# A change to a kernel

A Trainium2 kernel in raw Bass. Each change is traced through the code before it is run; then its result is given, and at the end why.

## The inputs

From the reference program:

~~~python
D_MODEL = 1024
BATCH = 1
SEQ = 1024
DEPTH = 2
GRID_W = 64
CTX_LEN = 256
EPS = 1e-6
Q_BLOCK = 128
ROPE_THETA = 10000.0
F32 = jnp.float32
POOL_WINDOWS = (2, 4, 8, 16)
POOL_GROUP = D_MODEL // 8
POOL_WIDTH = POOL_GROUP * len(POOL_WINDOWS)
DIFF_HEADS = 4
DIFF_HEAD_DIM = 64
DIFF_V_DIM = 2 * DIFF_HEAD_DIM
DIFF_QK_WIDTH = DIFF_HEADS * 2 * DIFF_HEAD_DIM
DIFF_WIDTH = DIFF_HEADS * DIFF_V_DIM
AB_IN_WIDTH = POOL_WIDTH + 2 * DIFF_QK_WIDTH + DIFF_WIDTH
AB_OUT_WIDTH = POOL_WIDTH + DIFF_WIDTH
MLA_HEADS = 16
MLA_NOPE = 64
MLA_ROPE = 32
MLA_QK = MLA_NOPE + MLA_ROPE
MLA_V = 64
MLA_Q_RANK = 384
MLA_KV_RANK = 256
FFN_HIDDEN = -(-(8 * D_MODEL) // (3 * 256)) * 256
N_AB = (DEPTH + 1) // 2
N_MLA = DEPTH // 2
kernel_name = "hybrid_pool_diffattn_mla_prefix_dit"
~~~

The reference program's inputs, by name, type and shape:

~~~text
x: float32 [1, 1024, 1024]
c: float32 [1, 1024]
ctx: float32 [1, 256, 1024]
c_ctx: float32 [1024]
mod_w: float32 [2, 1024, 6144]
mod_b: float32 [2, 6144]
norm_mix_g: float32 [2, 1024]
norm_ffn_g: float32 [2, 1024]
ffn_w_gate: float32 [2, 1024, 2816]
ffn_w_up: float32 [2, 1024, 2816]
ffn_w_down: float32 [2, 2816, 1024]
ab_w_in: float32 [1, 1024, 2048]
ab_w_out: float32 [1, 1024, 1024]
pool_w: float32 [1, 4, 128, 128]
pool_scale: float32 [1, 512]
diff_q_norm_g: float32 [1, 64]
diff_k_norm_g: float32 [1, 64]
diff_lam_q1: float32 [1, 64]
diff_lam_k1: float32 [1, 64]
diff_lam_q2: float32 [1, 64]
diff_lam_k2: float32 [1, 64]
diff_subln_g: float32 [1, 128]
mla_w_dq: float32 [1, 1024, 384]
mla_q_lat_g: float32 [1, 384]
mla_w_uq: float32 [1, 384, 1536]
mla_w_dkv: float32 [1, 1024, 288]
mla_kv_lat_g: float32 [1, 256]
mla_w_ukv: float32 [1, 256, 2048]
mla_q_norm_g: float32 [1, 96]
mla_k_norm_g: float32 [1, 96]
mla_w_out: float32 [1, 1024, 1024]
~~~

## The kernel

This version passes the check below. Parts that the changes do not touch are left out, as marked.

~~~python
from contextlib import ExitStack
import numpy as np
import concourse.bass as bass
from concourse import mybir
F32 = mybir.dt.float32
F32R = mybir.dt.float32r
ALU = mybir.AluOpType
ACT = mybir.ActivationFunctionType
AX = mybir.AxisListType
D = 1024
KT = D // 128
LAT, CTX = 1024, 256
T = LAT + CTX
# ... lines 14 to 18 left out
HEADS1, NOPE, ROPE, VD1 = 16, 64, 32, 64
QK1 = NOPE + ROPE
# ... lines 21 to 26 left out
BANK = 512
# ... lines 28 to 33 left out
    at = 0
# ... lines 35 to 57 left out
class Env:
# ... lines 59 to 61 left out
    def sbuf(self, ctx):
        return lambda name, shape, dt: ctx.enter_context(self.nc.sbuf_tensor(name, shape, dt))
    def phase(self, ctx):
# ... lines 65 to 67 left out
        def sem(name):
            self.live.append(self.nc.alloc_semaphore(name=name))
            return self.live[-1]
        return self.sbuf(ctx), sem
# ... lines 72 to 76 left out
def load_block(e, sp, p, i, j, src):
    sp.wait_ge(e.split_done, p.number(i, j) + 1)
    s = p.slots[j]
    sp.dma_start(e.raw[:, s, 0:src.shape[1]], src).then_inc(e.raw_full[s], 16)
# ... lines 81 to 98 left out
def products(nc, out, pairs):
    n = 3 * len(pairs)
    at = 0
    for sh, sl, mh, ml in pairs:
        for a, b in ((sh, mh), (sh, ml), (sl, mh)):
            last = nc.tensor.matmul(out, a, b, start=at == 0, stop=at == n - 1)
            at += 1
    return last
# ... lines 107 to 109 left out
def attention0(e, qs, ks, vs, P, p1, pt, o_sb, sq, tmp, ahi, alo, pooled, mixp, w_out):
    nc, S = e.nc, e.scratch
    N, PT, RING_P, SHARE = 10 * HEADS0, 6, 6, LAT // 2
    PAIR_COUNT, PERIODS = 5 * HEADS0, 10 * HEADS0 + 12
    first_unit = [sum(len(PAIRS0[y % 5]) for y in range(J)) for J in range(PAIR_COUNT + 1)]
    with ExitStack() as ctx:
        sb, sem = e.phase(ctx)
# ... lines 117 to 120 left out
        s = {x: sem("a0_" + x) for x in ("qk0", "qk1", "v0", "v1", "lat0", "lat1", "ctx", "top0", "top1", "topc", "n0", "n1", "e0", "e1",
# ... lines 122 to 133 left out
        def unit(J, k):
# ... lines 135 to 165 left out
        with nc.Block() as block:
            @block.sync
            def _(sp):
                def values(h):
                    if h >= 2:
                        sp.wait_ge(s["pv"], 21 * (h - 1))
                    sp.dma_start(vs[:, h % 2, :, :].rearrange("p t v -> p (t v)"), S["v0"][h, :, :]).then_inc(s[f"v{h % 2}"], 16)
# ... lines 173 to 192 left out
            def _(pe):
                def arrived(h):
# ... lines 195 to 197 left out
                    else:
                        pe.wait_ge(s[f"qk{h % 2}"], 192 * ((h + h % 2) // 2))
# ... lines 200 to 288 left out
            def _(act):
                def exps(n, m):
                    h, q = divmod(n, 10)
                    a = 0 if q < 8 else LAT
                    if m == 0:
# ... lines 294 to 296 left out
                        src, dst = e.ps[:, M0 + a:M0 + T], P[:, n % RING_P, a:T]
                        total = s0[:, h % 2, q:q + 1]
                    else:
# ... lines 300 to 304 left out
                        src, dst = e.ps[:, M1 - CTX:M1 + LAT - a], p1[n % 2][:, 0:T - a]
                        total = s1[:, n % 2:n % 2 + 1]
                    nc.scalar.activation(dst, src, ACT.Exp, bias=nb[:, n % 4, m:m + 1], accum_out=total).then_inc(s[f"e{m}"], 1)
# ... lines 308 to 350 left out
            def _(dve):
# ... lines 352 to 355 left out
                def context_top(n):
                    dve.wait_ge(s["ctx"], n + 1)
                    src = e.ps[:, CB:CB + 2 * CTX].rearrange("p (m k) -> p m k", m=2)
                    if n % 10 < 8:
                        nc.vector.tensor_reduce(mx[:, n % 4, :, 1], src, AX.X, ALU.max).then_inc(s["topc"], 1)
                    else:
                        nc.vector.tensor_reduce(nb[:, n % 4, :], src, AX.X, ALU.max, negate=True).then_inc(s["n0"], 1)
# ... lines 363 to 434 left out
            def _(pool):
                def combine(n):
# ... lines 437 to 442 left out
                    nc.gpsimd.tensor_tensor(P[:, slot, LAT:T], P[:, slot, LAT:T], p1[x][:, 0:CTX], ALU.add).then_inc(s["comb"], 1)
# ... lines 444 to 463 left out
    for at, a, n in POOL_SEGS:
        sp.dma_start(u[:, g, at:at + n], e.scratch["u0"][g, :, a:a + n]).then_inc(e.pool_in[g], 16)
def pool_mixer(e, ahi, alo, residual, x_dram, pooled, parts, weights):
# ... lines 467 to 470 left out
    with ExitStack() as ctx:
        sb, sem = e.phase(ctx)
        s = {x: sem("pm_" + x) for x in ("zero", "minus", "scaled", "sum", "src", "y", "hi", "lo", "x")}
# ... lines 474 to 477 left out
        with nc.Block() as block:
# ... lines 479 to 486 left out
            def _(pool):
                for a, b in POOL_PADS:
                    nc.gpsimd.memset(u[:, G - 1, a:b], 0.0).then_inc(s["zero"], 1)
            @block.vector
            def _(dve):
# ... lines 492 to 500 left out
                for g, w in enumerate(WINDOWS):
                    src, m = u[:, g, :], 1
                    a, b = 0, W
                    dve.wait_ge(e.pool_in[g], 16 * len(POOL_SEGS))
                    if g == G - 1:
                        dve.wait_ge(s["zero"], 3)
                    if g >= 2:
                        dve.wait_ge(s["y"], 3 * (g - 1))
                    while m < w:
                        dst = parts[2 * (g % 2) + m.bit_length() % 2]
# ... lines 511 to 516 left out
                        src, m = dst, 2 * m
                    if g == 0:
                        dve.wait_ge(e.pool_edge, 16)
                    for at, t, n in POOL_SEGS:
                        for x, y in ((at, 0), (at + n - PAD, PAD)):
                            nc.vector.tensor_tensor(src[:, x:x + PAD], src[:, x:x + PAD], edge[:, g, y:y + PAD],
                                                    ALU.mult).then_inc(s["src"], 1)
# ... lines 524 to 528 left out
            def _(pe):
# ... lines 530 to 539 left out
                for g in range(G):
                    pe.wait_ge(s["scaled"], g + 1)
                    pe.wait_ge(s["src"], 4 * g + 4)
# ... lines 543 to 560 left out
def heads1(e, cqh, cql, ckh, ckl, krt, ssb, spare):
    nc, S = e.nc, e.scratch
    KQ, KK = Q_RANK // 128, KV_RANK // 128
    NQ = HEADS1 * QK1
    OUTS = 4
# ... lines 566 to 569 left out
        at, taken = taken, taken + n
# ... lines 571 to 577 left out
    at = (TT + 1) * ROPE
    krot = e.squares[:, at:at + TT * ROPE].rearrange("p (t f) -> p t f", f=ROPE)
    with ExitStack() as ctx:
        sb, sem = e.phase(ctx)
# ... lines 582 to 586 left out
        at = e.ahead_at + 16 * NQ
# ... lines 588 to 594 left out
        s = {x: sem("h1_" + x) for x in (
            "cons", "whi", "wlo", "tab", "pre", "sw", "rc", "prep", "unitq", "unitk", "unitv", "sqq", "sqk", "ssq", "ssk",
            "sdq", "sdk", "rq", "rk", "rkr", "qs", "ks", "ra", "qrot", "kr", "turn", "hi", "lo", "vhi", "vlo")}
        wfull = [sem(f"h1_wfull{x}") for x in range(7)]
        stored = [sem(f"h1_stored{x}") for x in range(OUTS)]
        vstored = [sem(f"h1_vstored{x}") for x in range(2)]
        QB, KB, VBANK, TB = 0, 3 * BANK, (5 * BANK, 2 * BANK), 6 * BANK
        WORDER = (("q", 0), ("k", 0), ("q", 1), ("k", 1), ("q", 2), ("k", 2), ("k", 3))
        def raw(x):
            kind, n = WORDER[x]
            rows = KQ if kind == "q" else KK
            return qn[:, x % 4, 0:rows * BANK].rearrange("p (k f) -> p k f", f=BANK)
# ... lines 607 to 622 left out
        with nc.Block() as block:
            @block.sync
            def _(sp):
                sp.dma_start(tk, e.dram["rope_tab"]).then_inc(s["cons"], 16)
                sp.dma_start(gr, e.dram["rope_g"]).then_inc(s["cons"], 16)
                for x, (kind, n) in enumerate(WORDER):
                    if x < 2:
                        continue
                    if x >= 4:
                        sp.wait_ge(s["wlo"], x - 3)
                    src = e.dram["w_uq" if kind == "q" else "w_ukv"]
                    sp.dma_start(raw(x), src[n, :, :, :]).then_inc(wfull[x], 16)
                e.clear_old(sp)
                def store_turn(t, u):
                    n = turn_number(t, u)
                    if n is None:
                        return
                    which, g = turn_source(n)
                    dst = S[which + "1"]
# ... lines 642 to 649 stand in the diff
                    sp.wait_ge(s["vlo"], n + 1)
                    for x, buf in enumerate((vh, vl)):
                        sp.dma_start(S["v1"][x, t, :, half * BANK:(half + 1) * BANK], buf[:, n % 2, :].bitcast(F32))\
                          .then_inc(vstored[n % 2], 16)
                for t in range(TT + 2):
                    for u in range(8):
                        store_turn(t, u)
                        if t < TT and u in (4, 6):
                            store_v(t, u // 6)
                for x in range(OUTS):
                    sp.wait_ge(stored[x], 32 * (TURNS // OUTS))
# ... lines 661 to 663 left out
            def _(pool):
                pool.wait_ge(s["cons"], 32)
                nc.gpsimd.tensor_scalar(gr[:, 0, :], gr[:, 0, :], QK1 ** -0.5, 1.0, ALU.mult, ALU.mult).then_inc(s["tab"], 1)
                pool.wait_ge(s["tab"], 1)
                for x, (dst, n) in enumerate(((tq, QT), (tk, TT))):
                    nc.gpsimd.tensor_tensor(dst, tk[:, 0:n, :], gr[:, x:x + 1, :].broadcast_to([128, n, 2 * ROPE]),
# ... lines 670 to 677 left out
                def wide(ap):
                    return ap.rearrange("p (o f) -> p o f", o=1).broadcast_to([128, HEADS1, ap.shape[1]])
                def rope_q(t):
                    x = qn[:, t % 4, :].rearrange("p (h d) -> p h d", d=QK1)
                    pool.wait_ge(s["qs"], 2 * t + 2)
                    if t:
                        pool.wait_ge(s["qrot"], t)
                    nc.gpsimd.tensor_tensor(ra, x[:, :, NOPE:QK1], wide(tq[:, t, 0:32]), ALU.mult).then_inc(s["ra"], 1)
                    nc.gpsimd.tensor_tensor(rb[:, :, 0:16], x[:, :, NOPE + 16:QK1], wide(tq[:, t, 32:48]), ALU.mult)\
# ... lines 687 to 690 left out
                    nc.gpsimd.tensor_tensor(x[:, :, NOPE:QK1], ra, rb, ALU.add).then_inc(s["qrot"], 1)
# ... lines 692 to 704 left out
            def _(pe):
# ... lines 706 to 708 left out
                def query(t, n):
                    if t == 0:
                        pe.wait_ge(s["wlo"], split_at("q", n))
                    elif n == 0:
                        pe.wait_ge(s["qs"], 2 * t)
# ... lines 714 to 716 left out
                def key(t, n):
                    if t == 0:
                        pe.wait_ge(s["wlo"], split_at("k", n))
                    elif n == 0:
                        pe.wait_ge(s["ks"], t)
                    project(e.ps[:, KB + n * BANK:KB + (n + 1) * BANK], t, ckh, ckl, wkh, wkl, n, KK).then_inc(s["unitk"], 1)
                def value(t, n):
# ... lines 724 to 727 left out
                    if n == 1:
                        pe.wait_ge(s["qs"], 2 * min(t + 1, QT))
# ... lines 730 to 732 left out
                def turn(t, u):
# ... lines 734 to 737 left out
                    src = (qn, kn)[which == "k"]
                    if n % 8 == 0:
                        pe.wait_ge(s["qrot" if which == "q" else "kr"], 2 * g + 2)
                        pe.wait_ge(s["qs" if which == "q" else "ks"], 4 * g + 4 if which == "q" else 2 * g + 2)
                    if turn_before(n) is not None:
                        pe.wait_ge(s["lo"], turn_before(n) + 1)
                    if n >= WIDE:
                        pe.wait_ge(s["qs"], 2 * QT)
                    bank = turn_bank(n)
# ... lines 747 to 770 left out
            def _(act):
# ... lines 772 to 774 left out
                def high(t, u):
# ... lines 776 to 780 left out
                    if n >= OUTS:
                        act.wait_ge(stored[n % OUTS], 32 * (n // OUTS))
# ... lines 783 to 796 left out
                def root_q(t):
# ... lines 798 to 800 left out
                    nc.scalar.activation(sdq, ssq, ACT.Sqrt, bias=epsq[:, t:t + 1], scale=1.0 / QK1).then_inc(s["sdq"], 1)
                def root_k(t):
# ... lines 803 to 805 left out
                    nc.scalar.activation(sdk, ssk, ACT.Sqrt, bias=epsk[:, t:t + 1], scale=1.0 / QK1).then_inc(s["sdk"], 1)
# ... lines 807 to 836 left out
            def _(dve):
# ... lines 838 to 863 left out
                def scale_q(t, half):
                    if half == 0:
                        dve.wait_ge(s["sdq"], t + 1)
                        if t:
                            dve.wait_ge(s["qs"], 2 * t)
# ... lines 869 to 873 left out
                    nc.vector.tensor_tensor(qn[:, t % 4, cols].rearrange("p (h d) -> p h d", d=QK1),
                                            e.ps[:, QB + cols.start:QB + cols.stop].rearrange("p (h d) -> p h d", d=QK1),
                                            rq[:, 8 * half:8 * half + 8].rearrange("p (h o) -> p h o", o=1)
                                            .broadcast_to([128, HEADS1 // 2, QK1]), ALU.mult).then_inc(s["qs"], 1)
                def scale_k(t):
                    dve.wait_ge(s["sdk"], t + 1)
                    if t >= 2:
                        dve.wait_ge(s["kr"], t - 1)
                        dve.wait_ge(s["ks"], t - 1)
# ... lines 883 to 887 left out
                    nc.vector.tensor_tensor(kn[:, t % 4, :].rearrange("p (h d) -> p h d", d=QK1)[:, :, 0:NOPE],
                                            e.ps[:, KB:KB + 2 * BANK].rearrange("p (h d) -> p h d", d=NOPE),
                                            rk[:, t % 2, :].rearrange("p (h o) -> p h o", o=1).broadcast_to([128, HEADS1, NOPE]),
                                            ALU.mult).then_inc(s["ks"], 1)
# ... lines 892 to 907 left out
                nc.vector.tensor_scalar(ssr, ssr, 1.0 / QK1, EPS, ALU.mult, ALU.add).then_inc(s["pre"], 1)
# ... lines 909 to 937 left out
                        value_low(t, 1)
                    low(t, 7)
def attention1(e, oh, ol, residual, mixp, w_out, ring_at):
    nc, S = e.nc, e.scratch
    with ExitStack() as ctx:
        sb, sem = e.phase(ctx)
        qs = nc.alloc_sbuf_tensor_at("a1_q", [128, 2, 2, LAT], F32R, offset=ring_at)
        ks = nc.alloc_sbuf_tensor_at("a1_k", [128, 2, 2, T], F32R, offset=ring_at + 16 * LAT)
        vs = sb("a1_v", [128, 2, TT, 3 * VD1], F32R)
        p = sb("a1_p", [128, 2, LAT], F32)
        ph, pl = sb("a1_ph", [128, 2, LAT], F32R), sb("a1_pl", [128, 2, LAT], F32R)
# ... lines 949 to 955 stand in the diff
        AUX = MAXES + 2
        UNITS = {1: range(0, 3), 2: range(3, 6), 3: range(6, 9), 4: range(9, 12), 5: range(12, 15), 6: range(15, 18),
                 7: range(18, 20), 8: range(20, 22)}
        def unit(u):
            return (u // 2, u % 2) if u < 16 else (2 * (u - 16), 2)
        def walk(eng, step):
            def head(h, par, tiles, more=True):
                for kk in range(KS):
                    step(h, par, tiles, kk, more)
            head(0, 0, (0, None))
            with each(eng, HEADS1 // 2 - 1) as i:
                head(i * 2 + 1, 1, (i, i))
                head(i * 2 + 2, 0, (i + 1, i))
            head(HEADS1 - 1, 1, (HEADS1 // 2 - 1,) * 2, False)
        with nc.Block() as block:
            @block.sync
            def _(sp):
                free_at_start(sp, [(s["qk0"], 32), (s["auxr"], 2), (s["exp"], 8), (s["pv"], 2), (s["raw"], 1),
                                   (s["whole"], 1), (s["ohi"], 1), (s["out"], 1), (s["neg"], 1)])
# ... lines 975 to 988 stand in the diff
                        sp.dma_start(vs[:, par, :, at:at + VD1].bitcast(F32),
                                     S["v1"][x, :, :, bass.ds(h * VD1, VD1)].rearrange("t p v -> p t v"))\
                          .then_inc(s[f"v{par}"], 16)
                load(0, 0, True)
                load(1, 1, True)
                for k in range(KT):
                    sp.dma_start(residual[:, k, :], S["h"][k, :, :]).then_inc(s["x"], 16)
                with each(sp, HEADS1 // 2 - 1) as i:
                    load(i * 2 + 2, 0, False)
                    load(i * 2 + 3, 1, False)
                sp.wait_ge(s["st"], 2 * KS * HEADS1)
                for N in range(RING):
                    load_block(e, sp, mixp, 0, N, w_out[N, :, :])
                sp.wait_ge(s["x"], 16 * KT)
                e.clear_old(sp)
            @block.tensor
            def _(pe):
                def aux(g, par, u, first=False):
                    bank = XB + (u % 2) * BANK
                    if first:
                        bank = (XB, XB + BANK, OB, OB + BANK)[u % 4]
                    if u == 0:
# ... lines 1011 to 1017 stand in the diff
                            pe.wait_ge(s["unit"], 1)
                    if not first:
                        pe.wait_ge(s["auxr"], g * AUX + u + 1)
                    elif u >= 4:
                        pe.wait_ge(s["auxr"], u - 1)
                    if u >= MAXES:
                        for x in range(4):
                            q = (u - MAXES) * 4 + x
                            last = nc.tensor.matmul(e.ps[:, bank + x * 128:bank + (x + 1) * 128],
                                                    neg[:, q:q + 1].broadcast_to([128, 128]), ident[:], start=True, stop=True)
                    elif u < 16:
                        q, c = unit(u)
                        last = nc.tensor.matmul(e.ps[:, bank:bank + BANK], qs[0:QK1, par, 0, q * 128:(q + 1) * 128],
                                                ks[0:QK1, par, 0, c * BANK:(c + 1) * BANK], start=True, stop=True)
                    else:
                        for x in range(2):
                            q = unit(u)[0] + x
                            last = nc.tensor.matmul(e.ps[:, bank + x * CTX:bank + (x + 1) * CTX],
                                                    qs[0:QK1, par, 0, q * 128:(q + 1) * 128],
                                                    ks[0:QK1, par, 0, LAT:T], start=True, stop=True)
# ... lines 1038 to 1050 stand in the diff
                        pe.wait_ge(s[f"v{par}"], (h - par) * 16 + 32)
                        pe.wait_ge(s["raw"], h + 1)
                    vone, vl = vs[:, par, kk, 0:2 * VD1], vs[:, par, kk, 2 * VD1:3 * VD1]
                    pe.wait_ge(s["pl"], k * 2 + x + 1)
                    h_, l_ = ph[:, kk % 2, a:a + BANK], pl[:, kk % 2, a:a + BANK]
                    o = OB + a
                    nc.tensor.matmul(e.ps[:, o:o + BANK], vone, h_, start=kk == 0, stop=False)
                    nc.tensor.matmul(e.ps[0:VD1, o:o + BANK], vl, h_, start=False, stop=False)
                    last = nc.tensor.matmul(e.ps[:, o:o + BANK], vone, l_, start=False, stop=kk == KS - 1)
                    if x == 1:
# ... lines 1061 to 1083 stand in the diff
            @block.vector
            def _(dve):
                def read_aux(g, par, u, first=False):
                    bank = (XB, XB + BANK, OB, OB + BANK)[u % 4] if first else XB + (u % 2) * BANK
# ... lines 1088 to 1095 stand in the diff
                        nc.vector.tensor_reduce(top[:, q:q + 1, c], e.ps[:, bank:bank + BANK], AX.X, ALU.max).then_inc(s["auxr"], 1)
                    else:
                        nc.vector.tensor_reduce(top[:, q:q + 2, c], e.ps[:, bank:bank + BANK].rearrange("p (q k) -> p q k", k=CTX),
                                                AX.X, ALU.max).then_inc(s["auxr"], 1)
                    if u == MAXES - 1:
                        dve.wait_ge(s["auxr"], g * AUX + MAXES + 2)
                        nc.vector.tensor_reduce(neg[:, :], top[:, :, :], AX.X, ALU.max, negate=True).then_inc(s["neg"], 1)
                def step(h, par, tiles, kk, more):
                    if tiles[1] is not None and kk < QT:
                        recip(h - 1, kk)
                    if tiles[1] is not None and kk == QT:
                        divide(h - 1, 1 - par)
                    if more:
                        for u in UNITS.get(kk, ()):
                            if u == 0:
                                dve.wait_ge(s["neg"], h + 2)
                            read_aux(h + 1, 1 - par, u)
                    if kk == QT + 1 and tiles[1] is not None:
# ... lines 1114 to 1128 left out
                nc.vector.tensor_copy(ident[:], e.ident[:]).then_inc(s["unit"], 1)
                for u in range(AUX):
                    read_aux(0, 0, u, True)
                walk(dve, step)
                for x in range(QT):
                    recip(HEADS1 - 1, x)
                divide(HEADS1 - 1, 1)
                low(HEADS1 - 1, 1, HEADS1 // 2 - 1)
                dve.wait_ge(s["out"], HEADS1 + 1)
            @block.scalar
            def _(act):
                def step(h, par, tiles, kk, more):
                    k = h * KS + kk
                    for x in range(2):
                        act.wait_ge(s["st"], k * 2 + x + 1)
                        if x == 0:
                            act.wait_ge(s["pv"], k + 1)
                        c = slice(x * BANK, (x + 1) * BANK)
                        b = e.ps[:, (kk % 2) * 2 * BANK + x * BANK:(kk % 2) * 2 * BANK + (x + 1) * BANK]
                        nc.scalar.activation(ph[:, kk % 2, c], b, ACT.Exp).then_inc(s["exp"], 1)
                        nc.scalar.activation(p[:, kk % 2, c], b, ACT.Exp).then_inc(s["exp"], 1)
                    if kk == 0 and tiles[1] is not None:
                        copy_out(h - 1)
                    if kk == QT and tiles[1] is not None:
                        high(h - 1, 1 - par, tiles[1])
                def copy_out(g):
                    act.wait_ge(s["pv"], g * KS + KS + 2)
# ... lines 1156 to 1158 left out
                    act.wait_ge(s["whole"], g + 2)
                    nc.scalar.activation(place(oh, par, tile), whole[64 * par:64 * par + 64, :], ACT.Copy).then_inc(s["ohi"], 1)
                walk(act, step)
                copy_out(HEADS1 - 1)
                high(HEADS1 - 1, 1, HEADS1 // 2 - 1)
            @block.gpsimd
            def _(pool):
                def step(h, par, tiles, kk, more):
                    k = h * KS + kk
                    for x in range(2):
                        pool.wait_ge(s["exp"], k * 4 + 2 * x + 2 + 8)
# ... lines 1170 to 1185 stand in the diff
def krb_sq(krt, sq):
    return sq[:, 0:TT * ROPE].rearrange("p (t f) -> p t f", f=ROPE)
def partial(nc, out, pairs, k0, k1):
    n = len(pairs)
    for k in range(k0, k1):
        sh, sl, mh, ml = pairs[k]
        for x, (a, b) in enumerate(((sh, mh), (sh, ml), (sl, mh))):
            last = nc.tensor.matmul(out, a, b, start=k == 0 and x == 0, stop=k == n - 1 and x == 2)
    return last
def mixer_ffn(e, name, stream, h, hi, lo, n_tok, w_out, w_ffn, layer, hidden, latents=None, out=None, mixp=None, split=0):
    nc = e.nc
# ... lines 1197 to 1204 left out
    first = Piece(stream, slots(16, 4), 1)
# ... lines 1206 to 1214 left out
    with ExitStack() as ctx:
        sb, sem = e.phase(ctx)
# ... lines 1217 to 1243 left out
        s = {x: sem(f"{name}_{x}") for x in ("chunk", "res", "sq", "add", "sum", "rms", "rstd", "bc", "tmp", "nhi", "nwhole",
                                              "lo0", "lo1", "gate", "silu", "up", "prod", "hi", "lo", "down", "out", "vdone", "cond",
                                              "conds", "modb")}
        if not latents:
            s.update({x: sem(f"{name}_{x}") for x in ("half_hi", "half", "wsum", "product", "first", "gadd", "gsilu", "uadd", "uprod",
                                                      "tsum", "thi", "t3lo", "t2lo", "t1hi", "t1lo", "t4hi", "t4lo")})
        vfull = [sem(f"{name}_vfull{y}") for y in range(ROWS)]
        if latents:
            e.ahead = nc.alloc_sbuf_tensor_at("h1_qn", [128, 4, NQ1], F32, offset=e.ahead_at)
            t = {x: sem(f"{name}_t_{x}") for x in ("sq", "acc", "sum", "rms", "rstd", "bc", "tmp", "nhi", "nwhole", "lo0", "lo1",
# ... lines 1254 to 1260 left out
            tot, part = sg, hm
            TB = 6 * BANK
        else:
            stored = sem(f"{name}_stored")
# ... lines 1265 to 1284 left out
        def bank(J):
# ... lines 1286 to 1317 left out
        with nc.Block() as block:
            @block.sync
            def _(sp):
# ... lines 1321 to 1352 left out
                else:
                    sp.wait_ge(e.split_done, first.number(0, 3) + 1 + RING)
# ... lines 1355 to 1362 left out
                if latents:
# ... lines 1364 to 1370 left out
                    for x, w in enumerate(("w_uq", "w_ukv")):
                        src = e.dram[w][0, :, :, :].rearrange("p k f -> p (k f)")
                        sp.dma_start(e.ahead[:, x, 0:src.shape[1]], src).then_inc(e.pre_w[x], 16)
# ... lines 1374 to 1381 left out
            def _(pool):
# ... lines 1383 to 1420 left out
                def combine(i, x, dst, a, b, op):
                    nc.gpsimd.tensor_tensor(dst, a, b, op).then_inc(s["wsum"], 1)
                    pool.wait_ge(s["wsum"], i * 8 + x + 1)
                def arrived(i, j, p=mid):
                    pool.wait_ge(e.raw_full[p.slots[j]], p.filled(0 if p is end else i, j))
# ... lines 1426 to 1478 left out
                def accumulate(x):
# ... lines 1480 to 1482 left out
                    dst = total[:, (x // 8) * BANK:(x // 8 + 1) * BANK] if x < 16 else part[:, 0:BANK]
                    nc.gpsimd.tensor_tensor(dst, dst, sq[:, square_slot(x), :], ALU.add).then_inc(t["acc"], 1)
# ... lines 1485 to 1501 left out
            def _(pe):
# ... lines 1503 to 1587 left out
                def product(i, pos, idx, P):
                    pe.wait_ge(s["half"], i * HALVES + pos + 1)
                    bank = pbank[idx]
# ... lines 1591 to 1612 left out
                def gate_products(i):
# ... lines 1614 to 1627 left out
                    pe.wait_ge(s["first"], i * 2 + 1)
                    product(i, GATE[6], 6, 3)
                def up_products(i):
                    pe.wait_ge(s["gadd"], i * 7 + 7)
                    for x, P in enumerate((1, 2, 6, 7, 5, 4, 3)):
                        if x == 6:
                            pe.wait_ge(s["first"], i * 2 + 2)
# ... lines 1635 to 1702 left out
            def _(act):
# ... lines 1704 to 1780 left out
                def factor_high(dst, of, done_):
                    nc.scalar.activation(dst, of, ACT.Copy).then_inc(s[done_], 1)
                def first_part(i, idx):
                    act.wait_ge(s["product"], i * PRODUCTS + idx + 1)
                    nc.scalar.activation(part_at[0], e.ps[:, pbank[idx]:pbank[idx] + BANK], ACT.Copy).then_inc(s["first"], 1)
# ... lines 1786 to 1824 left out
                def tail_square(x):
                    act.wait_ge(s["out"], (pairs - 1) * NB + x + 3)
                    y = square_count(x)
                    if x < 16:
                        m, a, w, _ = last_uses[x][0]
                        src = h[:, m, a:a + w]
                        dst = total[:, a:a + w] if x in (0, 8) else sq[:, y % 2, :]
                    else:
                        m = last_uses[x][0][0]
                        src = h[:, m:m + 2, LAT:T]
                        dst = (part[:, 0:BANK] if x == 16 else sq[:, y % 2, :]).rearrange("p (m t) -> p m t", m=2)
# ... lines 1836 to 1841 left out
                def evict(x):
# ... lines 1843 to 1857 left out
                    dst = tot if j in (0, Q0) else part
# ... lines 1859 to 1880 left out
            def _(dve):
# ... lines 1882 to 1921 left out
                    nc.vector.tensor_tensor(total[:, a:a + w], total[:, a:a + w], sq[:, x % 2, 0:w], ALU.add).then_inc(s["add"], 1)
# ... lines 1923 to 2119 left out
                def turned(c):
                    a, w = CHUNKS[c]
                    dve.wait_ge(t["turn"], c + 1)
                    src = e.ps[:, TB:TB + w].rearrange("p (t f) -> p t f", f=128)
# ... lines 2124 to 2137 left out
                        nc.vector.tensor_tensor(tot[:, a:a + w], tot[:, a:a + w], part[:, a:a + w], ALU.add).then_inc(t["add"], 1)
# ... lines 2139 to 2161 left out
        e.nc.vector.scalar_tensor_tensor(junk, rows, 1.0, cond[c], ALU.mult, ALU.mult, accum_out=out[:, c:c + 1]).then_inc(done, 1)
def front(e, hi, lo, x, qs, ks):
    nc, S = e.nc, e.scratch
# ... lines 2165 to 2167 left out
    with ExitStack() as ctx:
        sb, sem = e.phase(ctx)
# ... lines 2170 to 2178 left out
        at = -(-nc.sbuf_base // 32) * 32
# ... lines 2180 to 2201 left out
        vfull = [sem(f"f_vfull{y}") for y in range(2)]
        stored = [sem(f"f_stored{y}") for y in range(FOUTS)]
        ustored = e.ustored = [sem(f"f_ustored{y}") for y in range(4)]
# ... lines 2205 to 2216 left out
        def bank(p, t):
# ... lines 2218 to 2232 left out
        with nc.Block() as block:
            @block.sync
            def _(sp):
# ... lines 2236 to 2245 left out
                def store_v(t):
                    slot = ordinal["v", t] % FOUTS
                    sp.wait_ge(s["vcopy"], t + 1)
                    dst = S["v0"].rearrange("h p (t v) -> t p h v", v=VD0)
# ... lines 2250 to 2252 left out
                def store_turn(n):
                    j, u, slot = n % 10 // 2, n % 2, ordinal["t", n] % FOUTS
                    dst = S["k0" if n < 10 else "q0"]
# ... lines 2256 to 2263 left out
                def store_u(i):
# ... lines 2265 to 2267 left out
                    sp.dma_start(S["u0"][h, :, a:a + w], tmp[:, i % 4, 0:w]).then_inc(ustored[i % 4], 16)
                sp.dma_start(e.vec[:], e.dram["vec"]).then_inc(e.consts, 16)
                sp.dma_start(e.ident[:], e.dram["ident"]).then_inc(e.consts, 16)
                sp.dma_start(e.sel[:], e.dram["sel"]).then_inc(e.consts, 16)
# ... lines 2272 to 2290 left out
                for k in range(KT):
                    sp.dma_start(x[:, k, BANK:T], e.dram["x"][k, :, BANK:T]).then_inc(xb[k], 16)
# ... lines 2293 to 2323 left out
            def _(pool):
# ... lines 2325 to 2364 left out
                for k in range(1, KT):
# ... lines 2366 to 2368 left out
                    nc.gpsimd.tensor_tensor(total[:, LAT:T], total[:, LAT:T], sq[:, k % 2, BANK:768], ALU.add).then_inc(s["addc"], 1)
# ... lines 2370 to 2400 left out
            def _(pe):
# ... lines 2402 to 2448 left out
                def unit(i):
# ... lines 2450 to 2480 left out
            def _(act):
# ... lines 2482 to 2508 left out
                def square_rest(k):
                    act.wait_ge(xb[k], 16)
                    if k == 0:
                        nc.scalar.activation(total[:, BANK:T], x[:, k, BANK:T], ACT.Square).then_inc(s["sqb"], 1)
# ... lines 2513 to 2516 left out
                    nc.scalar.activation(sq[:, k % 2, :], x[:, k, BANK:T], ACT.Square).then_inc(s["sqb"], 1)
                def value_high(t):
# ... lines 2519 to 2522 left out
                    nc.scalar.activation(oh[:, o % FOUTS, :].bitcast(F32), e.ps[:, bank(V, t):bank(V, t) + BANK], ACT.Copy).then_inc(s["vcopy"], 1)
                def square(p, t):
# ... lines 2525 to 2531 left out
                    nc.scalar.activation(sqh, e.ps[:, bank(p, t):bank(p, t) + BANK], ACT.Square).then_inc(s["squ"], 1)
# ... lines 2533 to 2544 left out
                def unit(i):
# ... lines 2546 to 2552 left out
                    nc.scalar.activation(tmp[:, i % 4, 0:w], e.ps[:, bank(U, i):bank(U, i) + w], ACT.Copy).then_inc(s["ut"], 1)
# ... lines 2554 to 2624 left out
            def _(dve):
# ... lines 2626 to 2659 left out
                def add(k, part):
                    a, b = ((0, BANK), (BANK, 2 * BANK))[part]
                    dve.wait_ge(s[("sq", "sqb")[part]], k + 1)
                    if k > 1:
                        dve.wait_ge(s[("add", "addb")[part]], k - 1)
                    nc.vector.tensor_tensor(total[:, a:b], total[:, a:b], sq[:, k % 2, 0:BANK], ALU.add)\
                      .then_inc(s[("add", "addb")[part]], 1)
# ... lines 2667 to 2697 left out
                nc.vector.tensor_scalar(e.qg1, e.vec[:, a:b], QK1 ** -0.5, None, ALU.mult).then_inc(s["gains"], 1)
# ... lines 2699 to 2714 left out
                nc.vector.tensor_tensor(e.mod[:, FIRST:MODS, :], e.ps[:, MB:MB + 2 * PEMODS].rearrange("p (n c) -> p n c", c=2),
                                        bias[:, FIRST:MODS, :].broadcast_to([128, PEMODS, 2]), ALU.add).then_inc(s["modb"], 1)
# ... lines 2717 to 2761 left out
def _walk0():
# ... lines 2763 to 2767 left out
    turns, outs, rows = {}, [], {}
    g = 0
    for i, (p, t) in enumerate(seq):
# ... lines 2771 to 2779 left out
        if (p == K0 and t >= 2) or p == Q0_ or (p == U0 and t < 6):
            rows[i] = 8 + len(rows)
    return seq, turns, outs, rows
# ... lines 2783 to 2792 left out
        for x in range(2):
            sp.dma_start(qt[64 * x:64 * x + 64, m, :].bitcast(F32), e.scratch["q0"][h, x, 64 * m:64 * m + 64, :]).then_inc(done, 16)
def program(nc, dram, out):
    e = Env(nc, dram)
    stream = Stream()
    top = ExitStack()
    with top:
        sb = e.sbuf(top)
        def sem(name):
            return top.enter_context(nc.semaphore(name))
# ... lines 2803 to 2809 stand in the diff
        small = sb("small", [128, 8], F32)
        e.eps, e.neg_lam, e.subln, e.qg0, e.qg1, e.spare = (small[:, x:x + 1] for x in range(6))
        e.mod = sb("mod", [128, DEPTH * 48, 2], F32)
        e.squares = sb("squares", [128, T], F32)
        e.gain = sb("gain", [128, 4, KT, 2], F32)
        e.consts, e.pre_k, e.pre_q = sem("consts"), sem("pre_k"), sem("pre_q")
        e.pre_w = [sem(f"pre_w{x}") for x in range(2)]
        e.pool_in = [sem(f"pool_in{g}") for g in range(len(WINDOWS))]
        e.pool_w, e.pool_edge, e.pool_zero = sem("pool_w"), sem("pool_edge"), sem("pool_zero")
        e.raw_full = [sem(f"raw_full{i}") for i in range(4)]
        e.split_hi, e.split_done, e.w_used = sem("split_hi"), sem("split_done"), sem("w_used")
# ... lines 2821 to 2835 left out
        def acts(c, name, n_tok=T, tiles=KT):
            return (e.sbuf(c)(name + "_hi", [128, tiles, n_tok], F32R), e.sbuf(c)(name + "_lo", [128, tiles, n_tok], F32R))
        left = -(-nc.sbuf_base // 32) * 32
        def at_left(name, offset, shape, dt):
            return nc.alloc_sbuf_tensor_at(name, shape, dt, offset=left + offset)
        ks = [at_left(f"a0_k{x}", 139264 - 30720 * x, [128, 2, 2, T], F32R) for x in range(2)]
        qs = [at_left(f"a0_q{x}", 159744 - 30720 * x, [128, 2, T], F32R) for x in range(2)]
        with ExitStack() as c:
            hi = e.sbuf(c)("mix0_hi", [128, KT, T], F32R)
# ... lines 2845 to 2850 left out
        at, size = nc.sbuf_top, 4 * LAT * Q_RANK // 128
# ... lines 2852 to 2921 left out
def _lay_out(i):
# ... lines 2923 to 2978 left out
    sel = np.ones((128, 130), np.float32)
# ... lines 2980 to 2988 left out
def kernel(**inputs):
# ... lines 2990 to 2993 left out
    dram = {k: nc.dram_tensor("in_" + k, v.shape, mybir.dt.from_np(v.dtype), kind="ExternalInput").ap()
# ... lines 2995 to 2999 left out
~~~

## The check

Each version is built for the chip and then run in the instruction-level simulator with its race detector on. The run must end, and the outputs must be finite and agree with the reference within bounds. A version can fail by a data race, a semaphore race, a deadlock, NaN or inf, wrong values, a read of memory that it has not written, or a refusal by the build. The simulator fills memory that was never written with NaN and refuses most reads of bytes that still belong to an earlier tile.

## Change 1, to the kernel above

~~~diff
--- before.py
+++ after.py
@@ -642,8 +642,8 @@
                     sp.wait_ge(s["lo"], n + 1)
                     u8 = n % 8
                     for x, buf in enumerate((oh, ol)):
-                        to = dst[4 * u8:4 * u8 + 4, :, 256 * g:256 * g + 256].rearrange("(h x) d t -> x d h t", x=2)
-                        sp.dma_start(to[x, :, :, :], buf[:, n % OUTS, :].rearrange("p (h t) -> p h t", h=2).bitcast(F32))\
+                        to = dst[2 * u8:2 * u8 + 2, x * QK1:(x + 1) * QK1, 256 * g:256 * g + 256].rearrange("h d t -> d h t")
+                        sp.dma_start(to, buf[:, n % OUTS, :].rearrange("p (h t) -> p h t", h=2).bitcast(F32))\
                           .then_inc(stored[n % OUTS], 16)
                 def store_v(t, half):
                     n = 2 * t + half
@@ -949,7 +949,8 @@
         raw, rec, whole = sb("a1_raw", [128, LAT], F32), sb("a1_recip", [64, LAT], F32), sb("a1_whole", [128, LAT], F32)
         top, neg = sb("a1_top", [128, QT, 3], F32), sb("a1_negmax", [128, QT], F32R)
         ident = sb("a1_ident", [128, 128], F32R)
-        s = {x: sem("a1_" + x) for x in ("early", "unit", "zero", "qk0", "qk1", "v0", "v1", "rows", "aux", "auxr", "neg", "st", "exp", "pl",
+        kc, qc = sb("a1_kc", [128, 2, T], F32R), sb("a1_qc", [128, 2, BANK], F32R)
+        s = {x: sem("a1_" + x) for x in ("early", "unit", "qk0", "qk1", "v0", "v1", "rows", "aux", "auxr", "neg", "st", "exp", "pl",
                                          "pv", "raw", "rec", "whole", "ohi", "out", "x")}
         OB, XB = 4 * BANK, 6 * BANK
         KS, MAXES = TT, 20
@@ -975,14 +976,22 @@
                 def load(h, par, first):
                     if not first:
                         sp.wait_ge(s["st"], h * 2 * KS - 2 * KS)
+                    def part(dst, name, r0, rows, at, a=0, b=None):
+                        src = S[name][bass.ds(h, 1), r0:r0 + rows, a:b].rearrange("o p t -> p (o t)")
+                        sp.dma_start(dst.bitcast(F32), src).then_inc(at, 16)
+                    full = s[f"qk{par}"]
+                    early = s["early"] if first and par == 0 else full
+                    part(ks[:, par, 0, :], "k1", 0, 128, early)
+                    part(qs[0:QK1, par, 0, :], "q1", 0, QK1, early)
+                    if first and par == 0:
+                        sp.wait_ge(early, 32)
+                    part(qs[QK1:128, par, 0, :], "q1", 0, 32, full)
+                    part(qs[:, par, 1, :], "q1", 32, 128, full)
+                    part(ks[0:64, par, 1, :], "k1", 128, 64, full)
+                    part(ks[64:128, par, 1, :], "k1", 0, 64, full)
                     for x in range(2):
-                        at = s["early"] if first and par == 0 and x == 0 else s[f"qk{par}"]
-                        sp.dma_start(qs[0:QK1, par, x, :].bitcast(F32), S["q1"][bass.ds(h * 2 + x, 1), :, :]
-                                     .rearrange("o p t -> p (o t)")).then_inc(at, 16)
-                        sp.dma_start(ks[0:QK1, par, x, :].bitcast(F32), S["k1"][bass.ds(h * 2 + x, 1), :, :]
-                                     .rearrange("o p t -> p (o t)")).then_inc(at, 16)
-                        if at is s["early"]:
-                            sp.wait_ge(at, 32)
+                        part(kc[64 * x:64 * x + 32, par, :], "k1", 64, 32, full)
+                        part(qc[64 * x:64 * x + 32, par, :], "q1", 160, 32, full, x * BANK, x * BANK + BANK)
                     if not first:
                         sp.wait_ge(s["pv"], h * KS - KS + 2)
                     for x, at in ((0, 0), (1, 2 * VD1)):
@@ -1011,7 +1020,7 @@
                         if first:
                             pe.wait_ge(s["early"], 32)
                         else:
-                            pe.wait_ge(s[f"qk{par}"], (g - par) * 32 + 64)
+                            pe.wait_ge(s[f"qk{par}"], (g - par) * 80 + 160)
                     if u == MAXES:
                         pe.wait_ge(s["neg"], g + 2)
                         if first:
@@ -1038,13 +1047,18 @@
                     last.then_inc(s["aux"], 1)
                 def scores(h, par, kk, x):
                     k, a = h * KS + kk, x * BANK
-                    if kk == 0 and x == 0:
-                        pe.wait_ge(s["auxr"], h * AUX + AUX + 2)
-                    kh_, kl_ = (ks[0:QK1 + 1, par, x, kk * 128:(kk + 1) * 128] for x in range(2))
-                    qh_, ql_ = (qs[0:QK1 + 1, par, y, a:a + BANK] for y in range(2))
                     pe.wait_ge(s["exp"], k * 4 + 2 * x + 2)
                     o = (kk % 2) * 2 * BANK + a
-                    products(nc, e.ps[:, o:o + BANK], [(kh_, kl_, qh_, ql_)]).then_inc(s["st"], 1)
+                    for y in range(2):
+                        nc.tensor.matmul(e.ps[:, o:o + BANK], ks[:, par, y, kk * 128:(kk + 1) * 128], qs[:, par, y, a:a + BANK],
+                                         start=y == 0, stop=False)
+                def scores_rest(h, par, kk):
+                    if kk == 0:
+                        pe.wait_ge(s["auxr"], h * AUX + AUX + 2)
+                    for x in range(2):
+                        o, r = (kk % 2) * 2 * BANK + x * BANK, slice(64 * x, 64 * x + 33)
+                        nc.tensor.matmul(e.ps[:, o:o + BANK], kc[r, par, kk * 128:(kk + 1) * 128], qc[r, par, :],
+                                         start=False, stop=True).then_inc(s["st"], 1)
                 def value(h, par, kk, x):
                     k, a = h * KS + kk, x * BANK
                     if kk == 0 and x == 0:
@@ -1061,23 +1075,25 @@
                         last.then_inc(s["pv"], 1)
                 def step(h, par, tiles, kk, more):
                     units = list(UNITS.get(kk, ())) if more else []
+                    following = (h, par, kk + 1) if kk < KS - 1 else (h + 1, 1 - par, 0) if more else None
                     for x in range(2):
-                        if kk < KS - 1:
-                            scores(h, par, kk + 1, x)
-                        elif more:
-                            scores(h + 1, 1 - par, 0, x)
+                        if following:
+                            scores(*following, x)
                         for u in units[x:x + 1]:
                             aux(h + 1, 1 - par, u)
+                    if following:
+                        scores_rest(*following)
                     value(h, par, kk, 0)
                     for u in units[2:]:
                         aux(h + 1, 1 - par, u)
                     value(h, par, kk, 1)
                 for u in range(AUX):
                     aux(0, 0, u, True)
-                pe.wait_ge(s["qk0"], 64)
-                pe.wait_ge(s["rows"], 8)
+                pe.wait_ge(s["qk0"], 160)
+                pe.wait_ge(s["rows"], 6)
                 for x in range(2):
                     scores(0, 0, 0, x)
+                scores_rest(0, 0, 0)
                 walk(pe, step)
             def place(buf, par, tile):
                 return buf[64 * par:64 * par + 64, bass.ds(tile, 1), 0:LAT].rearrange("p o t -> p (o t)")
@@ -1088,8 +1104,8 @@
                     dve.wait_ge(s["aux"], g * AUX + u + 1)
                     if u >= MAXES:
                         x = u - MAXES
-                        nc.vector.tensor_copy(qs[QK1:QK1 + 1, par, 0, x * BANK:(x + 1) * BANK],
-                                              e.ps[QK1:QK1 + 1, bank:bank + BANK]).then_inc(s["auxr"], 1)
+                        r = slice(64 * x + 32, 64 * x + 33)
+                        nc.vector.tensor_copy(qc[r, par, :], e.ps[r, bank:bank + BANK]).then_inc(s["auxr"], 1)
                         return
                     q, c = unit(u)
                     if u < 16:
@@ -1170,16 +1186,15 @@
                         c = slice(x * BANK, (x + 1) * BANK)
                         nc.gpsimd.tensor_tensor(pl[:, kk % 2, c], p[:, kk % 2, c], ph[:, kk % 2, c].bitcast(F32),
                                                 ALU.subtract).then_inc(s["pl"], 1)
-                zeros = p[:].rearrange("p x t -> p (x t)")[QK1:QK1 + 1, :]
-                nc.gpsimd.memset(zeros, 0.0).then_inc(s["zero"], 1)
-                pool.wait_ge(s["zero"], 1)
                 for par in range(2):
-                    for dst, one in ((ks[QK1:QK1 + 1, par, 0, :], 1.0), (ks[QK1:QK1 + 1, par, 1, :], 0.0), (qs[QK1:QK1 + 1, par, 1, :], 0.0)):
-                        nc.gpsimd.tensor_scalar(dst, zeros[:, 0:dst.shape[1]], one, 1.0, ALU.add, ALU.mult).then_inc(s["rows"], 1)
-                    pool.wait_ge(s["rows"], 4 * par + 3)
+                    for x in range(2):
+                        r = slice(64 * x + 32, 64 * x + 33)
+                        nc.gpsimd.tensor_scalar(kc[r, par, :], e.sel[r, 2:3].broadcast_to([1, T]), 1.0, 1.0, ALU.mult, ALU.mult)\
+                          .then_inc(s["rows"], 1)
+                    pool.wait_ge(s["rows"], 3 * par + 2)
                     nc.gpsimd.tensor_scalar(vs[:, par, :, VD1:2 * VD1], e.sel[:, 2:2 + VD1].rearrange("p (o v) -> p o v", o=1)
                                             .broadcast_to([128, TT, VD1]), 1.0, 1.0, ALU.mult, ALU.mult).then_inc(s["rows"], 1)
-                    pool.wait_ge(s["rows"], 4 * par + 4)
+                    pool.wait_ge(s["rows"], 3 * par + 3)
                 walk(pool, step)
                 for N in range(RING):
                     split_block(e, pool, mixp, 0, N, 1024)
@@ -2803,7 +2818,7 @@
         e.scratch = {n: nc.dram_tensor("scratch_" + n, shape, dt, kind="Internal").ap() for n, shape, dt in (
             ("q0", (HEADS0, 2, 128, T), F32), ("k0", (HEADS0, 2, 128, T), F32),
             ("v0", (HEADS0, 128, TT * VD0), F32), ("u0", (HEADS0, 128, T), F32),
-            ("q1", (HEADS1 * 2, QK1, LAT), F32), ("k1", (HEADS1 * 2, QK1, T), F32),
+            ("q1", (HEADS1, 2 * QK1, LAT), F32), ("k1", (HEADS1, 2 * QK1, T), F32),
             ("v1", (2, TT, 128, HEADS1 * VD1), F32), ("h", (KT, 128, LAT), F32))}
         e.ps = top.enter_context(nc.psum_tensor("ps", [128, 8 * BANK], F32))
         e.vec, e.ident, e.sel = sb("vec", [128, NVEC], F32), sb("ident", [128, 128], F32), sb("sel", [128, 130], F32)
~~~

### Trace

1. Hunks in order.
- `heads1`, `store_turn`: the DRAM destination of `oh`/`ol` becomes head-major with 192 rows.
- `attention1` declarations: new `kc` [128, 2, 1280] and `qc` [128, 2, 512], both F32R; semaphore `zero` is dropped.
- `load`: ten DMAs of row ranges into `qs`, `ks`, `kc`, `qc`, on `early` and `qk{par}`.
- `aux`: the `qk` threshold becomes `(g - par) * 80 + 160`.
- `scores` is split: two K=128 matmuls without an increment, then `scores_rest` with K=33 and the `st` increments.
- PE `step` and the prologue: `following`, `qk0` 160, `rows` 6.
- `read_aux`: the max row goes to `qc` row 32 or 96.
- Pool setup: the zero rows are gone; ones go to `kc` rows 32 and 96; the `rows` numbering changes.
- `program`: the shapes of `q1` and `k1`.

2. Scratch layout. The declaration is now `(HEADS1, 2 * QK1, LAT)`, that is (16, 192, 1024), and (16, 192, 1280) for k. The store writes `dst[2 * u8:2 * u8 + 2, x * QK1:(x + 1) * QK1, ...]`. For u8 = 0 this is heads 0–1, for u8 = 7 heads 14–15. With x = 0 (`oh`) the rows are 0–95 and with x = 1 (`ol`) 96–191. `"h d t -> d h t"` gives [96, 2, 256], the shape that `to[x]` had. Hi is therefore rows 0–95 and lo rows 96–191. `sp.wait_ge(stored[x], ...)` still ends the stores.

3. Does the packing still hold three products over 96 dimensions?
- y = 0, K side: `k1` rows 0–127 = khi[0:96], klo[0:32]. Q side: `q1` 0–95, then `q1` 0–31 at partitions 96–127 = qhi[0:96], qhi[0:32]. This gives khi·qhi in full and klo·qhi on 0–31.
- y = 1, Q side: `q1` 32–159 = qhi[32:96], qlo[0:64]. K side: `k1` 128–191 at 0–63 = klo[32:96], then `k1` 0–63 = khi[0:64]. This gives klo·qhi on 32–95 and khi·qlo on 0–63.
- Remainder: `kc` = `k1` 64–95 = khi[64:96]; `qc` = `q1` 160–191 = qlo[64:96].

All 288 products appear once. Row 32 adds 1 × negmax once, as the old row 96 did.

4. Halves of `qc`. `part(qc[64 * x:64 * x + 32, par, :], ..., x * BANK, x * BANK + BANK)` puts queries 0–511 at partitions 0–31 and 512–1023 at 64–95. `scores_rest` reads `r = slice(64 * x, 64 * x + 33)` and writes `o = ... + x * BANK`, the same half. `read_aux` copies `e.ps[r, bank:bank + BANK]` with r = 32 or 96. The aux matmul's stationary operand is `neg` broadcast to 128 columns, so all 128 PSUM partitions hold the same row, and partition 32 is as valid as 96. For x = 0 the queries are tiles 0–3, for x = 1 tiles 4–7. These agree.

5. Is `qk0` short? For `first` and par 0, two DMAs go to `early` (32), and the SP waits for exactly that. The rest is one `qs` tail, one `qs` y = 1, two `ks`, two `kc`, two `qc`: 8 × 16 = 128. The PE waits for 160, which looks like a hang. But `free_at_start(sp, [(s["qk0"], 32), ...` primes `qk0` with 32, just as `auxr` 2 and `exp` 8 fit the offsets in other waits. The old count checks: 32 + 32 = 64. The new one is 32 + 128 = 160. For g = 2 the threshold is 320 = 160 + 160; for g = 1 it is 160 from ten DMAs; for g = 3, 2·80 + 160 = 320; for g = 15, 14·80 + 160 = 1280 = 8·160. Every wait needs all increments so far, which suits the Trainium skill's DMA page: only the full count says that all data landed. The suspicion closes.

6. `rows`. Pool for par 0: two ones (2), wait 2, `vs` ones (3), wait 3. Par 1: 5, wait 5, then 6, wait 6. The PE waits for 6. The source `e.sel[r, 2:3]` is a column that `e.sel[:, 2:2 + VD1]` also supplies as ones for `vs`, on every partition. The output is [1, 1280] at partition 32 or 96, SBUF only, with immediates; nothing here touches PSUM.

7. First reads. `kc` rows 0–31 and 64–95 come from DMA, rows 32 and 96 from Pool; `qc` rows 0–31 and 64–95 from DMA, 32 and 96 from DVE. K = 33 reads exactly 0–32 and 64–96, so the unwritten 33–63 and 97–127 stay unread. `qs`/`ks` are filled on all 128 partitions for both y: 96 + 32, 128, 128, and 64 + 64. The removed zero rows and the memset of `p` fed only the old row 96, so nothing waits on `zero` any more in the diffed lines.

8. The `auxr` wait moved. `scores` for kk = 0 now runs before the maxima are in `qc`, but reads only `qs` and `ks`. `scores_rest` waits for `h * AUX + AUX + 2`: for h = 0, 24 = 2 primed + 22 reads. For h = 1 it is 46. `aux(h + 1, ., 20)` and 21 are issued at kk = 8, and `scores_rest` for the next head at kk = 9, so the PE does not wait on work queued behind itself. The last head has `more` False, so `following` is None at kk = 9.

9. PSUM reuse. `scores` waits for `k * 4 + 2 * x + 2`. With 8 primed, the exps for k − 2, half x, bring 8 + 4(k − 2) + 2x + 2, the same number. k = 0 gives 2 and k = 19 gives 78 for x = 0. The banks are (kk % 2)·2 + x, and KS = 10 keeps the parity over heads. Between opening and closing a group the PE writes only the other half's bank and the XB banks (or OB in the first aux). No other `start` clears the open bank. The first two matmuls and the third all write 128 partitions × 512 columns.

10. Do the two K=33 matmuls collide? They use row groups from 0 and from 64, and the tensor engine page of the Trainium skill allows start partitions 0, 32, 64, 96 and lets different row groups overlap. The PSUM page warns about different row tiles in one bank. Here x = 0 writes bank 2(kk % 2) and x = 1 the next one. The earlier writes to the x = 1 bank are full-height matmuls, which use all the row groups, so they are not a separate row tile beside it. Both operands start at the same partition. Matmuls complete in program order by the same skill page, so `st` rises x = 0 then x = 1, and ACT's `k * 2 + x + 1` reads a closed bank.

11. Overwrites. `load(h)` waits for st ≥ 20(h − 1). `st` still rises by 20 per head, the last rises coming after all matmuls of head h − 2 on `ks`, `qs`, `kc`, `qc`. The DVE write of `qc` row 32 for head g follows `aux`(g, 20), issued at kk = 8 of head g − 1, past every `scores_rest` of g − 2. Those DVE and Pool rows are disjoint from the DMA rows. Initial aux reads `qs[0:QK1]` while the tail DMA writes 96–127: disjoint partitions.

12. Operands of `part`. `"o p t -> p (o t)"` with o = 1 and a sliced t of 512 is a single run; the old form also merged a size-1 o whose stride did not match.

13. Space. `kc` adds 10,240 and `qc` 4,096 bytes per partition, 14,336 in all. `ring_at` and the rest of the allocation are in left-out lines, so the total cannot be formed.

14. Weighing. The riskiest new access is the K=33 read of `kc`/`qc`, closed by `pe.wait_ge(s["rows"], 6)`, the `qk` counts and `auxr` in `scores_rest`. What remains open is the unseen space and the builder's acceptance of a 33-row operand at partition 64. The forecast is a pass.

Verdict before the run: it passes the check (chance of passing: 80 in 100).

### Result

The version passed the check. It also gave the right result on a Trainium2 chip.

## Why change 1 passed

A near version failed with a data race:

~~~text
RaceCondition: Serialization hazard (Pool instruction with Q7 core 0 reading SBUF partitions 32-47 then Pool instruction with Q7 core 2 reading SBUF partitions 32-47): the earlier instruction is Pool instruction #588 and engine Pool is only synchronized with Pool instructions through #587 when the current instruction issues; two Q7 cores both reading, or both writing, the same 16 SBUF partitions at the same time can corrupt data and hang the Pool engine (seen on trn2 hardware). Make the Pool engine wait for the earlier instruction's completion before it issues the current one.
Earlier instruction:
[cut]
~~~

From that version to this one:

~~~diff
--- before.py
+++ after.py
@@ -1192,6 +1192,8 @@
                         nc.gpsimd.tensor_scalar(kc[r, par, :], e.sel[r, 2:3].broadcast_to([1, T]), 1.0, 1.0, ALU.mult, ALU.mult)\
                           .then_inc(s["rows"], 1)
+                    pool.wait_ge(s["rows"], 3 * par + 2)
                     nc.gpsimd.tensor_scalar(vs[:, par, :, VD1:2 * VD1], e.sel[:, 2:2 + VD1].rearrange("p (o v) -> p o v", o=1)
                                             .broadcast_to([128, TT, VD1]), 1.0, 1.0, ALU.mult, ALU.mult).then_inc(s["rows"], 1)
+                    pool.wait_ge(s["rows"], 3 * par + 3)
                 walk(pool, step)
                 for N in range(RING):
~~~

The place most easily broken is the order of Pool's setup instructions, which start on different partitions. The ones for `kc` use `r = slice(64 * x + 32, 64 * x + 33)`, so they start at partition 32 or 96. The `vs` copy starts at partition 0. Counted from each operand's start, core 0 serves partitions 32–47 in the x = 0 `kc` instruction, while core 2 serves them in the `vs` copy.

Both instructions read `e.sel`, and two cores reading the same 16 partitions at once is the hazard in the message, which states the rule. In this version `pool.wait_ge(s["rows"], 3 * par + 2)` separates them: the count is 2 after the two `kc` instructions of par 0 and 5 after those of par 1.

The near version lacks that wait and the later `3 * par + 3`. Its message reports core 0 then core 2 on partitions 32–47. That order fits the x = 0 `kc` instruction followed by the `vs` copy, likely of par 0; the message's listing is cut.

The second wait covers the reverse order: the `vs` copy of par 0, then the `kc` instruction of par 1. That wait missing alone is not run. The old setup had the same guards, `4 * par + 3` and `4 * par + 4`.

The trace in hindsight. The forecast was right. Steps 3 to 11 carry it: products, counts, first reads and bank reuse recount correctly. Step 6 counts the `rows` waits (2, 3, 5, 6) but never asks what they order within Pool, so the near version's risk went unexamined.

Step 9 is false in "(or OB in the first aux)": all 22 first aux units are issued before `scores(0, 0, 0, x)` opens a group, so none falls between opening and closing.

Step 6 took the ones in `e.sel` from its use for `vs`; its filling is partly left out. Step 13 could not total space. The result settles the space, the 33-row operands at partition 64 and the two row groups in step 10.

To carry over. When Pool instructions that start on different partitions follow one another and touch the same partitions, recompute each core's partitions from each operand's start and check for a completion wait between them, even when both only read.
